# A change to a kernel

A Trainium2 kernel in raw Bass. Each change is traced through the code before it is run; then its result is given, and at the end why.

## The inputs

From the reference program:

~~~python
D_MODEL = 1024
BATCH = 1
SEQ = 256
DEPTH = 2
N_MIXERS = 2
N_HEADS = 16
HEAD_DIM = D_MODEL // N_HEADS
D_ATTN = N_HEADS * HEAD_DIM
DILATED_GROUPS = ((128, 1), (512, 4), (2048, 16))
N_GROUPS = len(DILATED_GROUPS)
BLOCK = 128
D_FF = 7 * D_MODEL // 2
N_EXPERTS = 8
TOP_K = 2
RMS_EPS = 1e-6
kernel_name = 'hybrid_dilated_stickbreaking_moe'
_drawn_inputs = setup_inputs
def setup_inputs(seed: int = 0) -> dict:
    key = jax.random.key(seed)
    ks = jax.random.split(key, 14)
    n_a = (DEPTH + 1) // 2
    n_b = DEPTH // 2
    def w(k, shape, fan_in):
        return jax.random.normal(k, shape, jnp.float32) * (fan_in ** -0.5)
    return {
        'x': jax.random.normal(ks[0], (BATCH, SEQ, D_MODEL), jnp.float32),
        'mix_norm': 1.0 + 0.02 * jax.random.normal(ks[1], (DEPTH, D_MODEL), jnp.float32),
        'ffn_norm': 1.0 + 0.02 * jax.random.normal(ks[2], (DEPTH, D_MODEL), jnp.float32),
        'dil_w_in': w(ks[3], (n_a, D_MODEL, N_GROUPS * 3 * D_ATTN), D_MODEL),
        'dil_w_out': w(ks[4], (n_a, D_ATTN, D_MODEL), D_ATTN),
        'sb_w_qkv': w(ks[5], (n_b, D_MODEL, 3 * D_ATTN), D_MODEL),
        'sb_w_out': w(ks[6], (n_b, D_ATTN, D_MODEL), D_ATTN),
        'ffn_w_gate_up': w(ks[7], (n_a, D_MODEL, 2 * D_FF), D_MODEL),
        'ffn_w_down': w(ks[8], (n_a, D_FF, D_MODEL), D_FF),
        'moe_w_router': w(ks[9], (n_b, D_MODEL, N_EXPERTS), D_MODEL),
        'moe_w_gate_up': w(ks[10], (n_b, N_EXPERTS, D_MODEL, 2 * D_FF), D_MODEL),
        'moe_w_down': w(ks[11], (n_b, N_EXPERTS, D_FF, D_MODEL), D_FF),
        'final_norm': 1.0 + 0.02 * jax.random.normal(ks[12], (D_MODEL,), jnp.float32),
    }
def setup_inputs(seed=0):
    import zlib
    import numpy as np
    out = dict(_drawn_inputs(seed))
    spreads = {}
    factors = {}
    for name, (base, spread) in spreads.items():
        noise = np.random.default_rng([zlib.crc32(name.encode()), seed]).standard_normal(out[name].shape)
        drawn = base * np.exp(spread * noise) if base else spread * noise
        out[name] = __import__('jax').numpy.asarray(drawn.astype(out[name].dtype))
    for name, factor in factors.items():
        out[name] = (out[name] * factor).astype(out[name].dtype)
    return out
~~~

## The kernel

This version passes the check below. Parts that the changes do not touch are left out, as marked.

~~~python
import numpy as np
import concourse.bass as bass
from concourse import mybir
from concourse.alu_op_type import AluOpType as ALU
from contextlib import ExitStack
F32 = mybir.dt.float32
F32R = mybir.dt.float32r
I32 = mybir.dt.int32
ACT = mybir.ActivationFunctionType
AX = mybir.AxisListType
P = 128
T = 256
TT = T // P
D = 1024
KT = D // P
H, DH = 16, 64
G = 3
FF = 3584
NE = 8
# ... lines 20 to 29 stand in the diff
SB_UNITS = 3
OUT_SLABS = 4
FFN_SLABS = 2 * GU_CHUNKS + 2 * DOWN_GROUPS
# ... lines 33 to 39 left out
    def __init__(self, sem, start=0):
        self.sem, self.n, self.turn, self.per = sem, start, None, 0
    def step(self, by=1):
        self.n += by
        return by
# ... lines 45 to 53 left out
    def now(self, back=0):
        v = self.n - back
        return v if self.turn is None else self.turn * self.per + v
# ... lines 57 to 62 left out
def trunk(nc, x, mix_norm, ffn_norm, dil_w_in, dil_w_out, sb_w_qkv, sb_w_out, ffn_w_gate_up, ffn_w_down,
          moe_w_router, moe_w_gate_up, moe_w_down, final_norm, out):
    ctx = ExitStack()
    with ctx:
        at = [nc.sbuf_base + (-nc.sbuf_base) % 64]
        def place(name, shape, dt=F32, offset=None):
            size = int(np.prod(shape[1:])) * 4
            if offset is None:
                offset, at[0] = at[0], at[0] + size + (-size) % 64
            return nc.alloc_sbuf_tensor_at(name, shape, dt, offset=offset)
        raw = place("raw", [P, RAW, SK, SN])
        w_hi = place("w_hi", [P, SPLIT, SK, SN], F32R)
        w_lo = place("w_lo", [P, SPLIT, SK, SN], F32R)
# ... lines 76 to 93 stand in the diff
        region = at[0]
        a_qT = place("a_qT", [P, 2, G, 2 * T])
# ... lines 96 to 105 left out
        at[0] = region
# ... lines 107 to 111 left out
        at[0] = region
# ... lines 113 to 124 left out
        at[0] = region
# ... lines 126 to 131 left out
        yg = place("yg", [P, D])
        pick = place("pick", [P, TT, P])
        pick_w = place("pick_w", [P, TT, P])
# ... lines 135 to 141 stand in the diff
        gate_of = place("gate_of", [P, TT, 2 * NE + 1])
        counts = place("counts", [P, NE])
        most = place("most", [P, 1])
        turns_f = place("turns_f", [P, 1])
        turns_i = place("turns_i", [P, 1], I32)
        ends.append(at[0])
        assert max(ends) <= nc.sbuf_usable_end, (ends, nc.sbuf_usable_end)
        bank = [ctx.enter_context(nc.psum_tensor(f"bank{b}", [P, 512], F32)) for b in range(8)]
        def sem(name):
            return ctx.enter_context(nc.semaphore(name))
        raw_full = [sem(f"raw_full{i}") for i in range(RAW)]
# ... lines 153 to 160 stand in the diff
        s_ssq = sem("ssq_made")
        s_nstep = sem("norm_step")
        s_hn = sem("hn_made")
        s_xT = sem("xT_made")
        s_xhi = sem("xhi_made")
        s_xlo = sem("xlo_made")
        s_qkv = sem("qkv_read")
        s_h = sem("h_made")
# ... lines 169 to 191 left out
        s_olo = sem("o_lo_made")
# ... lines 193 to 201 stand in the diff
        s_clear = sem("cleared")
        s_pick = sem("pick_made")
        s_xg = sem("gathered")
        s_ghi = sem("g_hi_made")
        s_glo = sem("g_lo_made")
        s_msilu = sem("expert_silu_made")
        s_mread = sem("expert_gu_read")
# ... lines 209 to 215 stand in the diff
        s_scat = sem("scattered")
        s_added = sem("added")
# ... lines 218 to 224 stand in the diff
                    self[s] = Count(s, {s_split: RAW, s_free: SPLIT}.get(s, 0))
# ... lines 226 to 237 left out
        def _(sp):
            slabs = Slabs()
            free = Count(s_split)
            def load(src, narrow=False):
                slot, _ = slabs.next()
# ... lines 243 to 260 left out
            def load_down(w):
# ... lines 262 to 268 stand in the diff
            load_out(dil_w_out[0])
# ... lines 270 to 283 left out
            turns = sp.value_load(turns_i[0:1, 0:1], min_val=NE, max_val=2 * NE)
# ... lines 285 to 291 left out
            for n in range(2):
# ... lines 293 to 307 stand in the diff
                nc.gpsimd.memset(negslope[:, hd:hd + 1], -(2.0 ** (-8.0 * (hd + 1) / H)))
# ... lines 309 to 329 left out
            for g in range(G):
                for k0, n, base in ((0, P, 0), (P, T, P)):
                    ins = nc.gpsimd.affine_select(out=dist[:, g, k0:k0 + n], in_=dist[:, g, k0:k0 + n],
# ... lines 333 to 348 stand in the diff
            for c0, n in ((0, T), (T, P)):
# ... lines 350 to 354 left out
            for i in range(H):
# ... lines 356 to 370 stand in the diff
            filled = [Count(s) for s in raw_full]
            done = Count(s_free, SPLIT)
            def hi():
# ... lines 374 to 376 left out
                c[s_free].step()
# ... lines 378 to 387 stand in the diff
                    c[s_xT].step()
                    act.wait_ge(s_xT, c[s_xT].now())
                    nc.scalar.activation(
                        x_hi[:, 2 * b:2 * b + 2].rearrange("p k t -> p (k t)"), bank[b][:, :], ACT.Copy).then_inc(s_xhi, c[s_xhi].step())
            def ahead():
                hi()
            def y_hi_parts():
                c[s_xT].step()
                b = (c[s_xT].n - 1) % 4
# ... lines 397 to 404 stand in the diff
            def keep_unit(dst, scale):
                done.step()
                act.wait_ge(s_free, done.now())
# ... lines 408 to 422 left out
            for q in range(QUARTERS + 1):
                for u in range(DIL_UNITS):
                    if q < QUARTERS:
                        ahead()
                        g, part = divmod(u, 3)
# ... lines 428 to 442 left out
                    if q == QUARTERS and u in (2, 4):
                        ahead()
            y_hi_parts()
# ... lines 446 to 453 stand in the diff
                act.wait_ge(s_free, done.now())
# ... lines 455 to 458 left out
                nc.scalar.activation(f_hi[:, 2 * j:2 * j + 2].rearrange("p a t -> p (a t)"), f_h[:, j % 2],
                                     ACT.Copy).then_inc(s_fhi, 1)
            for j in range(GU_CHUNKS):
                ahead()
                ahead()
                gate(j)
# ... lines 465 to 472 stand in the diff
            def log_part(n):
# ... lines 474 to 502 left out
            for n in range(12, H + 2):
                head_slot(n)
                if n in (12, 13):
                    ahead()
# ... lines 507 to 522 stand in the diff
                    act.wait_ge(s_xg, c[s_xg].now())
# ... lines 524 to 529 stand in the diff
                for f in filled:
                    f.enter(item, 16 * FFN_SLABS // RAW)
                def silu(j):
                    done.step(2)
                    act.wait_ge(s_free, done.now())
# ... lines 535 to 537 left out
                def hidden_hi(j):
                    c[s_mT].step()
                    act.wait_ge(s_mT, c[s_mT].now())
                    nc.scalar.activation(m_hi[:, 2 * j:2 * j + 2].rearrange("p a s -> p (a s)"),
                                                         bank[2 + j % 2][:, 0:256], ACT.Copy).then_inc(s_mhi, c[s_mhi].step())
                for j in range(GU_CHUNKS):
# ... lines 544 to 548 left out
                    if j == 4:
# ... lines 550 to 575 stand in the diff
            done = Count(s_free, SPLIT)
            def lo():
# ... lines 578 to 580 left out
                nc.vector.tensor_tensor(w_lo[:, b], raw[:, a], w_hi[:, b].bitcast(F32),
                                                          ALU.subtract).then_inc(s_split, c[s_split].step())
            n_norm = [0]
            steps = Count(s_nstep)
            def inverse_root():
# ... lines 586 to 614 stand in the diff
                for b in range(4):
                    k = slice(2 * b, 2 * b + 2)
                    c[s_xhi].step()
                    dve.wait_ge(s_xhi, c[s_xhi].now())
# ... lines 619 to 632 stand in the diff
                c[s_xhi].step()
# ... lines 634 to 636 left out
                nc.vector.tensor_tensor(x_lo[:, k].rearrange("p k t -> p (k t)"), bank[(4, 6, 4, 2)[b]][:, :],
                                        x_hi[:, k].rearrange("p k t -> p (k t)").bitcast(F32),
                                        ALU.subtract).then_inc(s_xlo, 1)
            nc.vector.sem_inc(s_split, RAW)
# ... lines 641 to 676 left out
            for q in range(QUARTERS + 1):
                for u in range(DIL_UNITS):
# ... lines 679 to 692 left out
                    if q == QUARTERS and u in (2, 4):
                        ahead()
# ... lines 695 to 703 stand in the diff
                dve.wait_ge(s_silu, j + 1)
                if j >= 2:
                    dve.wait_ge(s_flo, j - 1)
                nc.vector.tensor_tensor(f_h[:, j % 2], f_sg[:, j % 2], bank[4 + 2 * (j % 2) + 1][:, :],
                                        ALU.mult).then_inc(s_gu, 1)
            for j in range(GU_CHUNKS):
# ... lines 710 to 724 stand in the diff
            def head_slot(n):
                if n < H:
# ... lines 727 to 730 left out
                    nc.vector.scalar_tensor_tensor(out=b_sp[:, n % 2], in0=z, scalar=0.0, in1=b_l[:, n % 2],
                                                   op0=ALU.max, op1=ALU.add).then_inc(s_sp, 1)
# ... lines 733 to 751 left out
            for n in range(12, H + 2):
                head_slot(n)
                if n in (12, 13):
# ... lines 755 to 763 stand in the diff
                                    ALU.subtract).then_inc(s_rtlo, 1)
            x_lo_parts()
            route = Count(s_rstep)
            def link(ins):
                ins.then_inc(s_rstep, route.step())
                dve.wait_ge(s_rstep, route.now())
# ... lines 770 to 813 stand in the diff
                    ins = nc.vector.tensor_scalar(pick[:, t], slot_no[:, :], slot_of[:, t, bass.ds(item, 1)], None,
                                                  ALU.is_equal)
                ins.then_inc(s_pick, c[s_pick].step())
            def tokens_lo():
                for b in range(2):
                    k = slice(4 * b, 4 * b + 4)
                    c[s_ghi].step()
                    dve.wait_ge(s_ghi, c[s_ghi].now())
# ... lines 822 to 836 stand in the diff
                    c[s_msilu].step()
                    dve.wait_ge(s_msilu, c[s_msilu].now())
                    dve.wait_ge(s_mT, c[s_mT].now(1 if j >= 2 else 0))
                    nc.vector.tensor_tensor(m_h[:, j % 2], m_sg[:, j % 2], bank[j % 2][:, 256:512],
                                                              ALU.mult).then_inc(s_mread, c[s_mread].step())
                    c[s_mT].step()
                def hidden_lo(j):
# ... lines 844 to 846 left out
                    nc.vector.tensor_tensor(
                        m_lo[:, k].rearrange("p a s -> p (a s)"), bank[2 + j % 2][:, 0:256],
                        m_hi[:, k].rearrange("p a s -> p (a s)").bitcast(F32), ALU.subtract).then_inc(s_mlo, c[s_mlo].step())
                for j in range(GU_CHUNKS):
                    ahead()
                    ahead()
                    hidden(j)
# ... lines 854 to 862 stand in the diff
                            ins = nc.vector.tensor_scalar(pick_w[:, t], slot_no[:, :], slot_of[:, t, bass.ds(item, 1)],
                                                          gate_of[:, t, bass.ds(item, 1)], ALU.is_equal, ALU.mult)
                        ins.then_inc(s_pickw, c[s_pickw].step())
                        c[s_putT].step()
                for kg in range(DOWN_GROUPS):
# ... lines 868 to 874 left out
                    if kg == 3:
# ... lines 876 to 883 stand in the diff
            slabs, c = Slabs(), counts_of()
            split = Count(s_split, RAW)
            def matmul(*a, **k):
                return nc.tensor.matmul(*a, **k)
            def next_slab():
                _, b = slabs.next()
# ... lines 890 to 897 left out
            def wait_tile(k):
                if k % 2 == 0 and new_x[0]:
                    c[s_xlo].step()
                    pe.wait_ge(s_xlo, c[s_xlo].now())
                    new_x[0] -= 1
            new_x = [0]
            def unit(dst, features):
# ... lines 905 to 907 left out
                for k in range(KT):
                    wait_tile(k)
                    for a in range(2):
                        out_ = dst[:, a * T:(a + 1) * T]
                        cols = slice(a * P, (a + 1) * P)
# ... lines 913 to 922 left out
            def out_part(ch, kh, part, banks, xh, xl, parts=2):
# ... lines 924 to 926 left out
                for kl in range(part * SK // parts, (part + 1) * SK // parts):
                    k = kh * SK + kl
                    for t in range(TT):
                        tok = slice(t * P, (t + 1) * P)
# ... lines 931 to 1002 left out
            for q in range(QUARTERS + 1):
                for u in range(DIL_UNITS):
# ... lines 1005 to 1033 left out
                    else:
# ... lines 1035 to 1045 left out
                        if u == 4:
                            pe.wait_ge(s_xlo, 7)
# ... lines 1048 to 1051 left out
            transpose_pair(3, bank[2], plain_tile)
            c[s_xlo].step(4)
# ... lines 1054 to 1060 stand in the diff
                    pe.wait_ge(s_gu, j - 1)
                by_features([bank[4 + 2 * (j % 2) + n] for n in range(2)])
            pe.wait_ge(s_gu, GU_CHUNKS)
            for kg in range(DOWN_GROUPS):
                pe.wait_ge(s_flo, 2 * kg + 2)
                for half in range(2):
                    b = next_slab()
                    for kl in range(SK):
                        k = kg * SK + kl
                        for t in range(TT):
                            tok = slice(t * P, (t + 1) * P)
# ... lines 1072 to 1078 stand in the diff
            def head_slot(n):
# ... lines 1080 to 1120 left out
            banks = ((0, 1), (5, 7))
            for n in range(12, H + 2):
# ... lines 1123 to 1126 left out
                if n in (14, 15):
                    pe.wait_ge(s_olo, 6)
                    out_part(n - 14, 1, 0, banks, y_hi, y_lo)
# ... lines 1130 to 1148 stand in the diff
            matmul(bank[5][:, 0:NE], before[:, :], took[:, 0], start=True, stop=True)
            matmul(bank[5][:, NE:2 * NE], ones[:, :], took[:, 0], start=True, stop=False)
# ... lines 1151 to 1158 stand in the diff
                for b in range(2):
                    for kk in range(4):
                        k = 4 * b + kk
                        for t in range(TT):
# ... lines 1163 to 1177 stand in the diff
                    c[s_mread].step()
                    pe.wait_ge(s_mread, c[s_mread].now())
                    pe.wait_ge(s_mlo, c[s_mlo].now(1 if j >= 2 else 0))
# ... lines 1181 to 1187 left out
                for j in range(GU_CHUNKS):
                    for kh in range(2):
# ... lines 1190 to 1194 left out
                        ins.then_inc(s_free, c[s_free].step())
# ... lines 1196 to 1204 stand in the diff
                        pe.wait_ge(s_added, c[s_added].now())
                        for t in range(TT):
                            ins = nc.tensor.transpose(bank[6][:, t * P:(t + 1) * P], pick_w[:, t], ident[:, :])
                        ins.then_inc(s_putT, c[s_putT].step())
                for kg in range(DOWN_GROUPS):
                    if kg == 1:
# ... lines 1211 to 1217 stand in the diff
                        b = next_slab()
# ... lines 1219 to 1222 left out
                        ins.then_inc(s_free, c[s_free].step())
                    if kg == 3:
# ... lines 1225 to 1235 stand in the diff
    import concourse.bacc as bacc
# ... lines 1237 to 1247 left out
~~~

## The check

Each version is built for the chip and then run in the instruction-level simulator with its race detector on. The run must end, and the outputs must be finite and agree with the reference within bounds. A version can fail by a data race, a semaphore race, a deadlock, NaN or inf, wrong values, a read of memory that it has not written, or a refusal by the build. The simulator fills memory that was never written with NaN and refuses most reads of bytes that still belong to an earlier tile. The race detector takes semaphore waits and drains, with what follows from them, as order. Queue order serves between TensorE's matmuls and transposes, except in the row-tile case below; on another engine it does not order a compute instruction's write after an earlier compute instruction's read, whatever the distance. It also counts as data races, when nothing orders them, two engines on one PSUM bank and 32-partition quadrant, reads included; two matmuls from different row tiles of one tiling mode into one bank and quadrant; and two Pool instructions in which different Q7 cores both read or both write the same 16 partitions, the cores being counted from each operand's start partition. A wait on an engine's compute instruction covers its earlier compute instructions. Most reads of SBUF or PSUM bytes last written under another tensor's name are refused, padding included.

## Change 1, to the kernel above

~~~diff
--- before.py
+++ after.py
@@ -20,10 +20,12 @@
 QUARTERS, QH = 4, 4
 QN = QH * DH
 SEEN = 3 * P
+ROOT_D_BITS = (D.bit_length() - 1) // 2
+assert D == 4 ** ROOT_D_BITS
 EPS = 1e-6
 MASKED = 1e30
 SK, SN = 4, 512
-RAW, SPLIT = 6, 3
+RAW, SPLIT = 7, 3
 GU_CHUNKS = FF // 256
 DOWN_GROUPS = FF // (SK * P)
 DIL_UNITS = 3 * G
@@ -76,18 +78,17 @@
         h = place("h", [P, TT, D])
         hn = place("hn", [P, TT, D])
         x_hi = place("x_hi", [P, KT, T], F32R)
-        x_lo_at = at[0]
         x_lo = place("x_lo", [P, KT, T], F32R)
-        squares = place("squares", [P, TT, D], offset=x_lo_at)
-        gains = place("gains", [P, 2, D])
+        gains = place("gains", [P, D])
         ident = place("ident", [P, P])
         ones = place("ones", [P, P])
         before = place("before", [P, P])
         from_on = place("from_on", [P, P])
         slot_no = place("slot_no", [P, P])
         negslope = place("negslope", [P, H])
-        ssq = place("ssq", [P, TT])
+        ssq = place("ssq", [P, 2, TT])
         rstd = place("rstd", [P, TT])
+        total = place("total", [P, TT])
         mean = place("mean", [P, TT])
         guess = place("guess", [P, TT], I32)
         newton = place("newton", [P, TT])
@@ -135,7 +136,9 @@
         put_w = place("put_w", [P, TT * P])
         w_rt = place("w_rt", [P, KT, NE])
         w_rt2 = place("w_rt2", [P, KT, 2, NE], F32R)
-        names = ["lg", "eq", "cand", "one1", "one2", "lg2", "took", "gate", "tmp", "rev", "rank"]
+        lgT = place("lgT", [2 * NE, T])
+        fold = place("fold", [2 * NE, NE])
+        names = ["cand", "one1", "one2", "lg2", "took", "gate", "tmp", "rev", "rank"]
         r = {n: place("r_" + n, [P, TT, NE]) for n in names}
         small = {n: place("r_" + n, [P, TT]) for n in ["m1", "c1", "m2", "c2", "d", "e", "den", "w1", "w2"]}
         slot_of = place("slot_of", [P, TT, 2 * NE + 1])
@@ -153,8 +156,8 @@
         s_hi = sem("hi_made")
         s_split = sem("split_made")
         s_free = sem("split_free")
-        s_x = sem("x_loaded")
-        s_gain = [sem(f"gain_loaded{i}") for i in range(2)]
+        s_x = [sem(f"x_loaded{t}") for t in range(TT)]
+        s_gain = sem("gain_loaded")
         s_const = sem("const_made")
         s_dint = sem("dint_used")
         s_dmask = sem("dmask_made")
@@ -193,9 +196,12 @@
         s_wrt = sem("router_loaded")
         s_rthi = sem("router_hi_made")
         s_rtlo = sem("router_lo_made")
+        s_lgT = sem("logitsT_made")
+        s_lgTread = sem("logitsT_read")
         s_lg = sem("logits_made")
         s_rstep = sem("route_step")
         s_took = sem("took_made")
+        s_diff = sem("logit_diff_made")
         s_e2 = sem("gate_exp_made")
         s_rank = sem("rank_made")
         s_routed = sem("routed")
@@ -209,7 +215,7 @@
         s_mT = sem("expert_hT_made")
         s_mhi = sem("m_hi_made")
         s_mlo = sem("m_lo_made")
-        s_yread = sem("expert_y_read")
+        s_yread = [sem(f"expert_y_read{half}") for half in range(2)]
         s_pickw = sem("pick_w_made")
         s_putT = sem("put_made")
         s_put = sem("put_read")
@@ -218,7 +224,7 @@
         s_out = sem("out_stored")
         ITEM = {s_hi: FFN_SLABS, s_split: FFN_SLABS, s_free: FFN_SLABS, s_pick: 1, s_xg: 2, s_ghi: 2, s_glo: 2,
                 s_msilu: GU_CHUNKS, s_mread: GU_CHUNKS, s_mT: GU_CHUNKS, s_mhi: GU_CHUNKS,
-                s_mlo: GU_CHUNKS, s_yread: 1, s_pickw: 1, s_putT: 1, s_put: 1, s_scat: 4, s_added: 4}
+                s_mlo: GU_CHUNKS, s_yread[0]: 1, s_yread[1]: 1, s_pickw: 1, s_putT: 1, s_put: 1, s_scat: 4, s_added: 4}
         def counts_of():
             class Counts(dict):
                 def __missing__(self, s):
@@ -262,7 +268,8 @@
                 for kg in range(DOWN_GROUPS):
                     for half in range(2):
                         load(square(w, kg, slice(half * SN, (half + 1) * SN)))
-            sp.dma_start(h[:, :, :], x[0].rearrange("(t p) d -> p t d", p=P)).then_inc(s_x, 16)
+            for t in range(TT):
+                sp.dma_start(h[:, t], x[0, t * P:(t + 1) * P]).then_inc(s_x[t], 16)
             for q in range(QUARTERS):
                 for u in range(DIL_UNITS):
                     load_unit(dil_w_in[0], u * D + q * QN)
@@ -293,15 +300,18 @@
                 slot, _ = slabs.next()
                 sp.wait_ge(s_split, turns * FFN_SLABS + DENSE_SLABS + n + 1)
                 sp.sem_inc(raw_full[slot], 16)
-            sp.wait_ge(s_hn, 10)
-            sp.dma_start(out[0].rearrange("(t p) d -> p t d", p=P), hn[:, :, :]).then_inc(s_out, 16)
-            sp.wait_ge(s_out, 16)
+            for half in range(2):
+                cols = slice(half * SN, (half + 1) * SN)
+                sp.wait_ge(s_hn, 9 + half)
+                sp.dma_start(out[0, :, cols].rearrange("(t p) d -> p t d", p=P), hn[:, :, cols]).then_inc(s_out, 16)
+            sp.wait_ge(s_out, 32)
         @block.gpsimd
         def _(pool):
             def gain(n, row):
-                pool.dma_start(gains[:, n % 2], row.partition_broadcast(P)).then_inc(s_gain[n % 2], 16)
+                if n >= 1:
+                    pool.wait_ge(s_hn, 2 * n)
+                pool.dma_start(gains[:, :], row.partition_broadcast(P)).then_inc(s_gain, 16)
             gain(0, mix_norm[0])
-            gain(1, ffn_norm[0])
             nc.gpsimd.memset(ones[:, :], 1.0)
             nc.gpsimd.memset(ident[:, :], 0.0)
             for hd in range(H):
@@ -333,16 +343,15 @@
                                                   compare_op=ALU.is_ge, fill=MASKED, base=base, pattern=[[-1, n]],
                                                   channel_multiplier=1)
             ins.then_inc(s_dmask, 1)
-            pool.wait_ge(s_hn, 2)
-            gain(2, mix_norm[1])
+            gain(1, ffn_norm[0])
             for j in range(GU_CHUNKS):
                 pool.wait_ge(s_fhi, j + 1)
                 nc.gpsimd.tensor_tensor(f_lo[:, 2 * j:2 * j + 2].rearrange("p a t -> p (a t)"), f_h[:, j % 2],
                                         f_hi[:, 2 * j:2 * j + 2].rearrange("p a t -> p (a t)").bitcast(F32),
                                         ALU.subtract).then_inc(s_flo, 1)
                 if j == 0:
-                    gain(3, ffn_norm[1])
-            pool.wait_ge(s_h, 3)
+                    gain(2, mix_norm[1])
+            pool.wait_ge(s_h, 8)
             nc.gpsimd.memset(keep[:, :], 1.0)
             nc.gpsimd.memset(hide[:, :], 0.0).then_inc(s_const, 1)
             pool.wait_ge(s_const, 3)
@@ -356,15 +365,17 @@
                 pool.wait_ge(s_sp, i + 1)
                 nc.gpsimd.tensor_tensor(b_sp[:, i % 2], b_sp[:, i % 2], keep[:, :], ALU.mult).then_inc(s_spm, 1)
                 if i == 0:
-                    gain(4, final_norm)
-            pool.wait_ge(s_h, 5)
+                    gain(3, ffn_norm[1])
+            pool.wait_ge(s_h, 12)
             pool.dma_start(w_rt[:, :, :].rearrange("p (a k) e -> p a k e", a=2), moe_w_router[0].rearrange("(a p k) e -> p a k e", p=P, k=SK)).then_inc(s_wrt, 16)
             nc.gpsimd.memset(yg[:, :], 0.0)
             nc.gpsimd.memset(slot_of[:, :, :], -1.0)
             nc.gpsimd.memset(gate_of[:, :, :], 0.0)
             nc.gpsimd.iota(r["rev"][:, :, :], [[0, TT], [-1, NE]], base=NE, channel_multiplier=0,
                            allow_small_or_imprecise_dtypes=True)
+            nc.gpsimd.tensor_tensor(fold[:, :], ident[0:2 * NE, 0:NE], ident[0:2 * NE, NE:2 * NE], ALU.add)
             nc.gpsimd.memset(put_w[:, :], 0.0).then_inc(s_clear, 1)
+            gain(4, final_norm)
         @block.scalar
         def _(act):
             slabs, c = Slabs(), counts_of()
@@ -378,10 +389,15 @@
                 act.wait_ge(s_free, c[s_free].now())
                 nc.scalar.activation(w_hi[:, b], raw[:, a], ACT.Copy).then_inc(s_hi, c[s_hi].step())
             c[s_free].n = 0
-            def norm():
-                c[s_ssq].step()
-                for t in range(TT):
-                    ins = nc.scalar.activation(squares[:, t], h[:, t], ACT.Square, accum_out=ssq[:, t:t + 1])
+            def sum_squares(half, t):
+                cols = slice(half * SN, (half + 1) * SN)
+                return nc.scalar.activation(hn[:, t, cols], h[:, t, cols], ACT.Square,
+                                            accum_out=ssq[:, half, t:t + 1])
+            def norm(n):
+                for half in range(2):
+                    for t in range(TT):
+                        act.wait_ge(s_h, (n - 1) * 2 * TT + half * TT + t + 1)
+                        ins = sum_squares(half, t)
                 ins.then_inc(s_ssq, 1)
             def x_hi_parts():
                 for b in range(4):
@@ -397,8 +413,11 @@
                 act.wait_ge(s_xT, c[s_xT].now())
                 nc.scalar.activation(x_hi[:, 2 * b:2 * b + 2].rearrange("p k t -> p (k t)"), bank[(4, 6, 4, 2)[b]][:, :],
                                      ACT.Copy).then_inc(s_xhi, c[s_xhi].step())
-            act.wait_ge(s_x, 16)
-            norm()
+            for t in range(TT):
+                act.wait_ge(s_x[t], 16)
+                for half in range(2):
+                    ins = sum_squares(half, t)
+            ins.then_inc(s_ssq, 1)
             ahead()
             x_hi_parts()
             ahead()
@@ -446,8 +465,7 @@
             ahead()
             ahead()
             done.step(OUT_SLABS)
-            act.wait_ge(s_h, 2)
-            norm()
+            norm(1)
             x_hi_parts()
             def gate(j):
                 done.step(2)
@@ -465,8 +483,7 @@
             for _ in range(2 * DOWN_GROUPS):
                 ahead()
             done.step(2 * DOWN_GROUPS)
-            act.wait_ge(s_h, 3)
-            norm()
+            norm(2)
             x_hi_parts()
             nc.scalar.preload_act_table_set("natural_log_exp_and_others")
             step = Count(s_astep)
@@ -507,16 +524,15 @@
             ahead()
             ahead()
             done.step(OUT_SLABS)
-            act.wait_ge(s_h, 5)
-            norm()
+            norm(3)
             act.wait_ge(s_wrt, 16)
             nc.scalar.activation(w_rt2[:, :, 0], w_rt[:, :, :], ACT.Copy).then_inc(s_rthi, 1)
             x_hi_parts()
-            act.wait_ge(s_took, 1)
+            act.wait_ge(s_lgT, 1)
+            nc.scalar.activation(lgT[:, :], bank[4][0:2 * NE, 0:T], ACT.Copy).then_inc(s_lgTread, 1)
+            act.wait_ge(s_diff, 1)
             nc.scalar.activation(small["e"][:, :], small["d"][:, :], ACT.Exp).then_inc(s_e2, 1)
             nc.scalar.preload_act_table_set("silu_and_others")
-            act.wait_ge(s_routed, 1)
-            turns = act.value_load(turns_i[0:1, 0:1], min_val=NE, max_val=2 * NE)
             def tokens_hi():
                 for b in range(2):
                     c[s_xg].step()
@@ -524,6 +540,8 @@
                     nc.scalar.activation(
                         g_hi[:, 4 * b:4 * b + 4].rearrange("p k s -> p (k s)"), bank[6 + b][:, :], ACT.Copy).then_inc(s_ghi, c[s_ghi].step())
             tokens_hi()
+            act.wait_ge(s_routed, 1)
+            turns = act.value_load(turns_i[0:1, 0:1], min_val=NE, max_val=2 * NE)
             with act.Fori(0, turns) as item:
                 c.enter(ITEM, item)
                 done.enter(item, FFN_SLABS)
@@ -550,26 +568,34 @@
                         c[s_putT].step()
                         act.wait_ge(s_putT, c[s_putT].now())
                         nc.scalar.activation(put_w[:, :], bank[6][:, 0:T], ACT.Copy).then_inc(s_put, c[s_put].step())
+                def keep_y(half):
+                    done.step()
+                    act.wait_ge(s_free, done.now())
+                    nc.scalar.activation(yg[:, half * SN:(half + 1) * SN], bank[4 + half][:, :],
+                                         ACT.Copy).then_inc(s_yread[half], c[s_yread[half]].step())
+                done.step(2 * DOWN_GROUPS - 2)
                 for kg in range(DOWN_GROUPS):
                     ahead()
+                    if kg == DOWN_GROUPS - 1:
+                        keep_y(0)
                     ahead()
                     if kg == 0:
                         hidden_hi(GU_CHUNKS - 1)
                     if kg == 3:
                         tokens_hi()
-                done.step(2 * DOWN_GROUPS)
-                act.wait_ge(s_free, done.now())
-                for n in range(2):
-                    ins = nc.scalar.activation(yg[:, n * SN:(n + 1) * SN], bank[4 + n][:, :], ACT.Copy)
-                ins.then_inc(s_yread, c[s_yread].step())
+                    if kg == DOWN_GROUPS - 1:
+                        keep_y(1)
                 c.leave(ITEM, turns, {s_hi, s_free, s_mread, s_msilu, s_mT, s_mhi, s_putT, s_put, s_xg,
-                                      s_ghi, s_yread})
+                                      s_ghi, *s_yread})
                 done.leave(turns)
                 for f in filled:
                     f.leave(turns)
-            c[s_added].step(4)
-            act.wait_ge(s_added, c[s_added].now())
-            norm()
+            for half in range(2):
+                for t in range(TT):
+                    c[s_added].step()
+                    act.wait_ge(s_added, c[s_added].now())
+                    ins = sum_squares(half, t)
+            ins.then_inc(s_ssq, 1)
         @block.vector
         def _(dve):
             slabs, c = Slabs(), counts_of()
@@ -586,29 +612,31 @@
                 def link(ins):
                     ins.then_inc(s_nstep, steps.step())
                     dve.wait_ge(s_nstep, steps.now())
-                link(nc.vector.tensor_scalar(mean[:, :], ssq[:, :], 1.0 / D, EPS, ALU.mult, ALU.add))
-                link(nc.vector.tensor_scalar(guess[:, :], mean[:, :].bitcast(I32), 1, None, ALU.logical_shift_right))
-                link(nc.vector.tensor_scalar(rstd[:, :].bitcast(I32), guess[:, :], -1.0, float(0x5F3759DF), ALU.mult,
-                                             ALU.add))
+                link(nc.vector.scalar_tensor_tensor(out=total[:, :], in0=ssq[:, 0], scalar=D * EPS, in1=ssq[:, 1],
+                                                    op0=ALU.add, op1=ALU.add))
+                nc.vector.tensor_scalar(mean[:, :], total[:, :], -0.5 / D, None, ALU.mult)
+                link(nc.vector.tensor_scalar(guess[:, :], total[:, :].bitcast(I32), 1, None, ALU.logical_shift_right))
+                link(nc.vector.tensor_scalar(rstd[:, :].bitcast(I32), guess[:, :], -1.0,
+                                             float(0x5F3759DF + (ROOT_D_BITS << 23)), ALU.mult, ALU.add))
                 for _ in range(3):
                     for t in range(TT):
                         ins = nc.vector.scalar_tensor_tensor(
                             out=newton[:, t:t + 1], in0=rstd[:, t:t + 1], scalar=mean[:, t:t + 1],
                             in1=rstd[:, t:t + 1], op0=ALU.mult, op1=ALU.mult)
                     link(ins)
-                    link(nc.vector.tensor_scalar(newton[:, :], newton[:, :], -0.5, 1.5, ALU.mult, ALU.add))
-                    link(nc.vector.tensor_tensor(rstd[:, :], rstd[:, :], newton[:, :], ALU.mult))
+                    link(nc.vector.scalar_tensor_tensor(out=rstd[:, :], in0=newton[:, :], scalar=1.5, in1=rstd[:, :],
+                                                        op0=ALU.add, op1=ALU.mult))
             def norm():
                 n = n_norm[0]
                 n_norm[0] += 1
                 dve.wait_ge(s_ssq, n + 1)
                 inverse_root()
-                dve.wait_ge(s_gain[n % 2], 16 * (n // 2 + 1))
+                dve.wait_ge(s_gain, 16 * (n + 1))
                 for half in range(2):
                     cols = slice(half * SN, (half + 1) * SN)
                     for t in range(TT):
                         ins = nc.vector.scalar_tensor_tensor(out=hn[:, t, cols], in0=h[:, t, cols],
-                                                             scalar=rstd[:, t:t + 1], in1=gains[:, n % 2, cols],
+                                                             scalar=rstd[:, t:t + 1], in1=gains[:, cols],
                                                              op0=ALU.mult, op1=ALU.mult)
                     ins.then_inc(s_hn, 1)
             def x_lo_parts():
@@ -619,14 +647,13 @@
                     nc.vector.tensor_tensor(x_lo[:, k].rearrange("p k t -> p (k t)"), bank[b][:, :],
                                             x_hi[:, k].rearrange("p k t -> p (k t)").bitcast(F32),
                                             ALU.subtract).then_inc(s_xlo, 1)
-            def add_chunk(ch, *second):
+            def add_chunk(ch, banks):
                 done.step()
                 dve.wait_ge(s_free, done.now())
+                cols = slice(ch * SN, (ch + 1) * SN)
                 for t in range(TT):
-                    cols = slice(ch * SN, (ch + 1) * SN)
-                    ins = nc.vector.tensor_tensor(h[:, t, cols], h[:, t, cols],
-                                                  bank[((0, 1), second)[ch][t]][:, :], ALU.add)
-                ins.then_inc(s_h, 1)
+                    nc.vector.tensor_tensor(h[:, t, cols], h[:, t, cols], bank[banks[t]][:, :],
+                                            ALU.add).then_inc(s_h, 1)
             def ahead():
                 lo()
             def y_lo_parts():
@@ -695,9 +722,9 @@
             y_lo_parts()
             ahead()
             done.step(QUARTERS * DIL_UNITS + OUT_SLABS - 2)
-            add_chunk(0, 4, 6)
+            add_chunk(0, (0, 1))
             ahead()
-            add_chunk(1, 4, 6)
+            add_chunk(1, (4, 6))
             norm()
             x_lo_parts()
             def gated(j):
@@ -710,15 +737,12 @@
                 ahead()
                 ahead()
                 gated(j)
-            for _ in range(2 * DOWN_GROUPS):
+            for _ in range(2 * DOWN_GROUPS - 1):
                 ahead()
-            done.step(FFN_SLABS)
-            dve.wait_ge(s_free, done.now())
-            for t in range(TT):
-                for n in range(2):
-                    cols = slice(n * SN, (n + 1) * SN)
-                    ins = nc.vector.tensor_tensor(h[:, t, cols], h[:, t, cols], bank[2 * t + n][:, :], ALU.add)
-            ins.then_inc(s_h, 1)
+            done.step(FFN_SLABS - 2)
+            add_chunk(0, (0, 2))
+            ahead()
+            add_chunk(1, (1, 3))
             norm()
             x_lo_parts()
             dve.wait_ge(s_const, 7)
@@ -755,9 +779,9 @@
                     ahead()
             ahead()
             done.step(QUARTERS * SB_UNITS + OUT_SLABS - 2)
-            add_chunk(0, 5, 7)
+            add_chunk(0, (0, 1))
             ahead()
-            add_chunk(1, 5, 7)
+            add_chunk(1, (5, 7))
             norm()
             dve.wait_ge(s_rthi, 1)
             nc.vector.tensor_tensor(w_rt2[:, :, 1], w_rt[:, :, :], w_rt2[:, :, 0].bitcast(F32),
@@ -770,44 +794,33 @@
             def over_experts(v):
                 return v[:, :].unsqueeze(2).to_broadcast([P, TT, NE])
             def first_of_max(lg, m, cand1, one):
-                link(nc.vector.tensor_reduce(small[m][:, :], r[lg][:, :, :], AX.X, ALU.max))
-                link(nc.vector.tensor_tensor(r["eq"][:, :, :], r[lg][:, :, :], over_experts(small[m]), ALU.is_equal))
-                link(nc.vector.tensor_tensor(r["cand"][:, :, :], r["eq"][:, :, :], r["rev"][:, :, :], ALU.mult))
+                link(nc.vector.tensor_reduce(small[m][:, :], lg, AX.X, ALU.max))
+                for t in range(TT):
+                    ins = nc.vector.scalar_tensor_tensor(out=r["cand"][:, t], in0=lg[:, t],
+                                                         scalar=small[m][:, t:t + 1], in1=r["rev"][:, t],
+                                                         op0=ALU.is_equal, op1=ALU.mult)
+                link(ins)
                 link(nc.vector.tensor_reduce(small[cand1][:, :], r["cand"][:, :, :], AX.X, ALU.max))
-                link(nc.vector.tensor_tensor(r[one][:, :, :], r["rev"][:, :, :], over_experts(small[cand1]),
-                                             ALU.is_equal))
+                return nc.vector.tensor_tensor(r[one][:, :, :], r["rev"][:, :, :], over_experts(small[cand1]),
+                                               ALU.is_equal)
             dve.wait_ge(s_clear, 1)
             dve.wait_ge(s_lg, 1)
-            halves = bank[4][:, 0:2 * TT * NE].rearrange("p (t a e) -> p t a e", t=TT, a=2)
-            link(nc.vector.tensor_copy(r["tmp"][:, :, :], halves[:, :, 1]))
-            link(nc.vector.tensor_tensor(r["lg"][:, :, :], halves[:, :, 0], r["tmp"][:, :, :], ALU.add))
-            first_of_max("lg", "m1", "c1", "one1")
+            logits = bank[6][:, 0:TT * NE].rearrange("p (t e) -> p t e", t=TT)
+            link(first_of_max(logits, "m1", "c1", "one1"))
             link(nc.vector.scalar_tensor_tensor(out=r["lg2"][:, :, :], in0=r["one1"][:, :, :], scalar=-3e38,
-                                                in1=r["lg"][:, :, :], op0=ALU.mult, op1=ALU.add))
-            first_of_max("lg2", "m2", "c2", "one2")
-            link(nc.vector.tensor_tensor(small["d"][:, :], small["m2"][:, :], small["m1"][:, :], ALU.subtract))
+                                                in1=logits, op0=ALU.mult, op1=ALU.add))
+            link(first_of_max(r["lg2"][:, :, :], "m2", "c2", "one2"))
             nc.vector.tensor_tensor(r["took"][:, :, :], r["one1"][:, :, :], r["one2"][:, :, :],
                                     ALU.add).then_inc(s_took, 1)
-            dve.wait_ge(s_e2, 1)
-            link(nc.vector.tensor_scalar(small["den"][:, :], small["e"][:, :], 1.0, None, ALU.add))
-            link(nc.vector.reciprocal(small["w1"][:, :], small["den"][:, :]))
-            link(nc.vector.tensor_tensor(small["w2"][:, :], small["w1"][:, :], small["e"][:, :], ALU.mult))
-            link(nc.vector.tensor_tensor(r["gate"][:, :, :], r["one1"][:, :, :], over_experts(small["w1"]), ALU.mult))
-            link(nc.vector.tensor_tensor(r["tmp"][:, :, :], r["one2"][:, :, :], over_experts(small["w2"]), ALU.mult))
-            for n in range(2):
-                link(nc.vector.tensor_tensor(gate_of[:, :, n * NE:(n + 1) * NE], r["gate"][:, :, :], r["tmp"][:, :, :],
-                                             ALU.add))
+            nc.vector.tensor_tensor(small["d"][:, :], small["m2"][:, :], small["m1"][:, :],
+                                    ALU.subtract).then_inc(s_diff, 1)
+            dve.wait_ge(s_took, 1)
             dve.wait_ge(s_rank, 1)
             rank = bank[5][:, 0:TT * NE].rearrange("p (t e) -> p t e", t=TT)
             link(nc.vector.scalar_tensor_tensor(out=r["rank"][:, :, :], in0=rank, scalar=1.0, in1=r["took"][:, :, :],
                                                 op0=ALU.add, op1=ALU.mult))
+            nc.vector.tensor_scalar(slot_of[:, :, NE:2 * NE], r["rank"][:, :, :], -1.0 - P, None, ALU.add)
             link(nc.vector.tensor_scalar(slot_of[:, :, 0:NE], r["rank"][:, :, :], -1.0, None, ALU.add))
-            link(nc.vector.tensor_scalar(slot_of[:, :, NE:2 * NE], r["rank"][:, :, :], -1.0 - P, None, ALU.add))
-            link(nc.vector.tensor_reduce(most[:, :], bank[5][:, TT * NE:TT * NE + NE], AX.X, ALU.max))
-            link(nc.vector.tensor_scalar(turns_f[:, :], most[:, :], float(P), float(NE), ALU.is_gt, ALU.mult))
-            nc.vector.tensor_scalar(turns_i[:, :], turns_f[:, :], float(NE), None, ALU.add).then_inc(s_routed, 1)
-            dve.wait_ge(s_routed, 1)
-            turns = dve.value_load(turns_i[0:1, 0:1], min_val=NE, max_val=2 * NE)
             def pick_tokens(item):
                 dve.wait_ge(s_xg, c[s_xg].now())
                 for t in range(TT):
@@ -822,15 +835,30 @@
                     nc.vector.tensor_tensor(
                         g_lo[:, k].rearrange("p k s -> p (k s)"), bank[6 + b][:, :],
                         g_hi[:, k].rearrange("p k s -> p (k s)").bitcast(F32), ALU.subtract).then_inc(s_glo, c[s_glo].step())
-            def add_expert(t):
-                for n in range(2):
-                    cols = slice(n * SN, (n + 1) * SN)
+            def add_expert(half, banks):
+                cols = slice(half * SN, (half + 1) * SN)
+                for t in range(TT):
                     c[s_scat].step()
                     dve.wait_ge(s_scat, c[s_scat].now())
-                    nc.vector.tensor_tensor(h[:, t, cols], h[:, t, cols], bank[6 + n][:, :], ALU.add).then_inc(s_added, c[s_added].step())
+                    nc.vector.tensor_tensor(h[:, t, cols], h[:, t, cols], bank[banks[t]][:, :],
+                                            ALU.add).then_inc(s_added, c[s_added].step())
             pick_tokens(0)
             c[s_xg].step(2)
+            link(nc.vector.tensor_reduce(most[:, :], bank[5][:, TT * NE:TT * NE + NE], AX.X, ALU.max))
+            link(nc.vector.tensor_scalar(turns_f[:, :], most[:, :], float(P), float(NE), ALU.is_gt, ALU.mult))
+            nc.vector.tensor_scalar(turns_i[:, :], turns_f[:, :], float(NE), None, ALU.add).then_inc(s_routed, 1)
             tokens_lo()
+            dve.wait_ge(s_e2, 1)
+            link(nc.vector.tensor_scalar(small["den"][:, :], small["e"][:, :], 1.0, None, ALU.add))
+            link(nc.vector.reciprocal(small["w1"][:, :], small["den"][:, :]))
+            link(nc.vector.tensor_tensor(small["w2"][:, :], small["w1"][:, :], small["e"][:, :], ALU.mult))
+            link(nc.vector.tensor_tensor(r["gate"][:, :, :], r["one1"][:, :, :], over_experts(small["w1"]), ALU.mult))
+            link(nc.vector.tensor_tensor(r["tmp"][:, :, :], r["one2"][:, :, :], over_experts(small["w2"]), ALU.mult))
+            for n in range(2):
+                link(nc.vector.tensor_tensor(gate_of[:, :, n * NE:(n + 1) * NE], r["gate"][:, :, :], r["tmp"][:, :, :],
+                                             ALU.add))
+            dve.wait_ge(s_routed, 1)
+            turns = dve.value_load(turns_i[0:1, 0:1], min_val=NE, max_val=2 * NE)
             with dve.Fori(0, turns) as item:
                 c.enter(ITEM, item)
                 def hidden(j):
@@ -854,9 +882,9 @@
                     if j >= 1:
                         hidden_lo(j - 1)
                     if j == 1:
-                        add_expert(0)
+                        add_expert(0, (6, 7))
                     if j == 2:
-                        add_expert(1)
+                        add_expert(1, (6, 7))
                     if j == 3:
                         dve.wait_ge(s_putT, c[s_putT].now())
                         for t in range(TT):
@@ -876,8 +904,8 @@
                         tokens_lo()
                 c.leave(ITEM, turns, {s_hi, s_split, s_pick, s_xg, s_ghi, s_glo, s_msilu, s_mT, s_mread, s_mhi, s_mlo,
                                       s_scat, s_added, s_putT, s_pickw})
-            add_expert(0)
-            add_expert(1)
+            add_expert(0, (6, 7))
+            add_expert(1, (0, 1))
             norm()
         @block.tensor
         def _(pe):
@@ -1054,7 +1082,7 @@
             pe.wait_ge(s_xlo, c[s_xlo].now())
             for ch in range(2):
                 out_part(ch, 1, 1, banks, x_hi, x_lo)
-            pe.wait_ge(s_h, 2)
+            pe.wait_ge(s_h, 4)
             transpose_x(adjacent_tile)
             for j in range(GU_CHUNKS):
                 if j >= 2:
@@ -1072,7 +1100,7 @@
                             ins = three(bank[2 * t + half][:, :], (f_hi[:, k, tok], f_lo[:, k, tok]),
                                         (w_hi[:, b, kl], w_lo[:, b, kl]), start=k == 0, stop=k == FF // P - 1)
                     ins.then_inc(s_free, c[s_free].step())
-            pe.wait_ge(s_h, 3)
+            pe.wait_ge(s_h, 8)
             transpose_x(plain_tile)
             def head_part(tile, n, tok):
                 return tile[(n % 2) * DH:(n % 2 + 1) * DH, n // 2, tok]
@@ -1130,19 +1158,20 @@
             pe.wait_ge(s_olo, H // 2)
             for ch in range(2):
                 out_part(ch, 1, 1, banks, y_hi, y_lo)
-            pe.wait_ge(s_h, 5)
+            pe.wait_ge(s_h, 12)
             transpose_x(adjacent_tile)
-            new_x[0] = 0
-            c[s_xlo].step(4)
-            pe.wait_ge(s_xlo, c[s_xlo].now())
             pe.wait_ge(s_rtlo, 1)
+            for k in range(KT):
+                wait_tile(k)
+                for part, xx in enumerate((x_hi, x_lo)):
+                    ins = matmul(bank[4][0:2 * NE, 0:T], w_rt2[:, k].rearrange("p a e -> p (a e)"), xx[:, k],
+                                 start=k == 0 and part == 0, stop=k == KT - 1 and part == 1)
+            ins.then_inc(s_lgT, 1)
+            pe.wait_ge(s_clear, 1)
+            pe.wait_ge(s_lgTread, 1)
             for t in range(TT):
-                tok = slice(t * P, (t + 1) * P)
-                for k in range(KT):
-                    for part, xx in enumerate((x_hi, x_lo)):
-                        ins = matmul(bank[4][:, 2 * t * NE:2 * (t + 1) * NE], xx[:, k, tok],
-                                     w_rt2[:, k].rearrange("p a e -> p (a e)"),
-                                     start=k == 0 and part == 0, stop=k == KT - 1 and part == 1)
+                ins = matmul(bank[6][:, t * NE:(t + 1) * NE], lgT[:, t * P:(t + 1) * P], fold[:, :], start=True,
+                             stop=True)
             ins.then_inc(s_lg, 1)
             pe.wait_ge(s_took, 1)
             took = r["took"]
@@ -1151,8 +1180,6 @@
             matmul(bank[5][:, NE:2 * NE], before[:, :], took[:, 1], start=False, stop=True)
             matmul(bank[5][:, 2 * NE:3 * NE], ones[:, :], took[:, 0], start=True, stop=False)
             matmul(bank[5][:, 2 * NE:3 * NE], ones[:, :], took[:, 1], start=False, stop=True).then_inc(s_rank, 1)
-            pe.wait_ge(s_routed, 1)
-            turns = pe.value_load(turns_i[0:1, 0:1], min_val=NE, max_val=2 * NE)
             def gather():
                 c[s_pick].step()
                 pe.wait_ge(s_pick, c[s_pick].now())
@@ -1163,15 +1190,17 @@
                             ins = matmul(bank[6 + b][:, kk * P:(kk + 1) * P], hn[:, t, adjacent_tile(k)], pick[:, t],
                                          start=t == 0, stop=t == TT - 1)
                     ins.then_inc(s_xg, c[s_xg].step())
-            def scatter(t):
-                if t == 0:
-                    pe.wait_ge(s_yread, c[s_yread].now())
-                for n in range(2):
-                    pe.wait_ge(s_added, c[s_added].now())
-                    matmul(bank[6 + n][:, :], put_w[:, t * P:(t + 1) * P],
-                                            yg[:, n * SN:(n + 1) * SN], start=True, stop=True).then_inc(s_scat, c[s_scat].step())
+            def scatter(half, banks):
+                pe.wait_ge(s_yread[half], c[s_yread[half]].now())
+                for t in range(TT):
+                    if banks[t] >= 6:
+                        pe.wait_ge(s_added, c[s_added].now())
+                    matmul(bank[banks[t]][:, :], put_w[:, t * P:(t + 1) * P], yg[:, half * SN:(half + 1) * SN],
+                           start=True, stop=True).then_inc(s_scat, c[s_scat].step())
                 c[s_added].step(2)
             gather()
+            pe.wait_ge(s_routed, 1)
+            turns = pe.value_load(turns_i[0:1, 0:1], min_val=NE, max_val=2 * NE)
             with pe.Fori(0, turns) as item:
                 c.enter(ITEM, item)
                 def transpose_hidden(j):
@@ -1196,9 +1225,9 @@
                     if j >= 1:
                         transpose_hidden(j - 1)
                     if j == 1:
-                        scatter(0)
+                        scatter(0, (6, 7))
                     if j == 2:
-                        scatter(1)
+                        scatter(1, (6, 7))
                     if j == 4:
                         c[s_pickw].step()
                         pe.wait_ge(s_pickw, c[s_pickw].now())
@@ -1211,7 +1240,7 @@
                         transpose_hidden(GU_CHUNKS - 1)
                     if kg == 0:
                         pe.wait_ge(s_mlo, c[s_mlo].now(GU_CHUNKS - 3))
-                        pe.wait_ge(s_yread, c[s_yread].now())
+                        pe.wait_ge(s_yread[1], c[s_yread[1]].now())
                     else:
                         pe.wait_ge(s_mlo, c[s_mlo].now(GU_CHUNKS - 2 * kg - 2))
                     for half in range(2):
@@ -1225,11 +1254,12 @@
                         c[s_put].step()
                         pe.wait_ge(s_put, c[s_put].now())
                         gather()
-                c[s_yread].step()
+                for y in s_yread:
+                    c[y].step()
                 c.leave(ITEM, turns, {s_split, s_free, s_glo, s_mread, s_mlo, s_mT, s_scat, s_added, s_pickw,
-                                      s_putT, s_put, s_pick, s_xg, s_yread})
-            scatter(0)
-            scatter(1)
+                                      s_putT, s_put, s_pick, s_xg, *s_yread})
+            scatter(0, (6, 7))
+            scatter(1, (0, 1))
 _INS = ["x", "mix_norm", "ffn_norm", "dil_w_in", "dil_w_out", "sb_w_qkv", "sb_w_out", "ffn_w_gate_up", "ffn_w_down",
         "moe_w_router", "moe_w_gate_up", "moe_w_down", "final_norm"]
 def kernel(**inputs):
~~~

### Trace

1. The hunks in order.
- Constants: `ROOT_D_BITS`; `RAW` 6→7.
- Buffers: `squares` is removed, `gains` becomes [P,D], `ssq` [P,2,TT], `total` is new; `lgT` and `fold` are added, `r["lg"]` and `r["eq"]` dropped.
- Semaphores: `s_x` per token tile, one `s_gain`, `s_lgT`, `s_lgTread`, `s_diff`, `s_yread` per half.
- SP: x loaded in two DMAs, out stored in two.
- Pool: `gain` waits on `s_hn`; the `s_h` thresholds become 8 and 12; `fold` is made; `gain(4)` goes last.
- ACT: squares go into `hn` by half and tile; `lgT` copy; `tokens_hi` before the turns load; `keep_y`.
- DVE: Newton rewritten, `add_chunk` by banks, routing reordered, `add_expert` by half.
- PE: `s_h` 4/8/12, transposed router on bank 4 and fold on bank 6, `scatter` by half, the last on banks 0 and 1.

2. `RAW` = 7. FFN_SLABS = 28+14 = 42, and 42/7 = 6, so `16 * FFN_SLABS // RAW` = 96 is exact. Dense slabs: 36+4+42+12+4 = 98 = 14·7, so the slot at loop entry is static, and 42 keeps it so each turn. `nc.vector.sem_inc(s_split, RAW)` gives 7. Slab i is loaded at `s_split` ≥ i+1, and slab i−7's split raises it to 7+(i−7)+1 = i+1. The tail's `turns * FFN_SLABS + DENSE_SLABS + n + 1` is the same formula. The seventh slab costs 8192 bytes a partition, `gains` returns 4096 and `lgT` takes 1024. The total cannot be formed because placements are left out.

3. Squares in `hn`. Does ACT overwrite `hn` while PE still reads it? `norm(1)` waits for `s_h` 1, 2, 3, 4. `add_chunk` raises `s_h` once per t, chunk outer, which is ACT's half/t order. The add waited on `s_free` from a PE slab issued after the transposes of `hn`, and a wait covers earlier instructions. `norm(2)` uses 5..8, `norm(3)` 9..12. After the loop, `s_added` at 4·turns+1 follows a scatter issued after the last gather. DVE writes `hn` only past `s_ssq`, put on ACT's last square. The next round's writes to `ssq` follow an `s_h` or `s_added` from DVE later than its linked read. Closed.

4. `gains` with one buffer. `gain(n)` waits `s_hn` ≥ 2n: 2, 4, 6, 8. Each norm raises `s_hn` twice, so norm n−1 has finished reading. DVE waits 16(n+1), and successive DMAs are separated by that wait. Could Pool block something DVE needs first? `gain(2)` sits past the first `s_fhi`, after norm 1; `gain(3)` past the first `s_sp`, after norm 2; `gain(4)` follows the `s_clear` memset. No cycle appears.

5. The root. total = ssq0 + 1024·1e-6 + ssq1; mean = −total/2048. The bit constant adds 5<<23, a factor 32 = √1024, so the seed approximates 1/√(total/1024). Newton: r·mean·r = −0.5·m·r², then (that + 1.5)·r. `mean` has no link of its own, but the following link on `guess` covers it. The value is right.

6. `add_chunk` in the dense FFN. PE writes `bank[2 * t + half]`, so half 0 is banks (0,2) and half 1 banks (1,3), as passed. `done` takes 40, then 41 and 42; slab 41 (counted from one) is half 0 of the last group. Banks 1 and 3 are being written while 0 and 2 are read, so no bank is shared. Does holding one `ahead` back starve PE? The 28+13 earlier calls already cover slab 41. PE's later waits on 4, 8 and 12 cover all four adds.

7. Router. `w_rt2[:, k]` [128,16] is stationary and `xx[:, k]` [128,256] moving, out [16,256] on bank 4, start only at k=0 part 0. `wait_tile` waits at k = 0, 2, 4, 6, replacing the removed `step(4)` and wait. `transpose_x` setting `new_x` to four is on unseen lines; the removed reset to 0 agrees with that. ACT copies under `s_lgT`, and PE waits `s_lgTread`. `fold` rows j and 8+j both carry a one in column j, which sums the halves. Pool writes `fold` before the `s_clear` memset, which PE awaits; its region's old readers ended before `s_h` 12. Both fold matmuls start and stop, so clearing bits loses nothing.

8. DVE reads logits from bank 6. Each instruction has one PSUM tensor input: `in0=lg[:, t]` against SBUF `rev`, then `in1=logits` against `one1`. The Trainium skill's PSUM page allows at most one for VectorE. Could gather overwrite bank 6 early? It waits `s_pick`, issued after linked later steps. `took` is awaited by DVE itself before the rank step; the unlinked upper half of `slot_of` is covered by the next link.

9. Startup order. DVE picks, makes `turns_i`, then runs `tokens_lo`, which waits on ACT's `s_ghi`. ACT reaches that after `s_diff`, already issued, and after `s_xg`; PE's gather needs only `s_pick`. No engine waits backwards. `most` reads bank 5 before `s_routed`, and PE enters the loop only after `s_routed`. `gate_of` is written by DVE with links before the loop.

10. `keep_y`. In a turn, `done` has 28 from `silu`, then 12 → 40, `keep_y(0)` 41, `keep_y(1)` 42. At the last group, does ACT wait before preparing slab 41? The two-slab lead, visible in the tail's two dummy grants, means slabs 41 and 42 were split earlier. Bank 4 is read while PE works on the other half; the matmul's bank line is left out, but the former copy took halves from `bank[4 + n]`. PE's `s_yread[1]` wait before kg 0 covers both copies, since half 1 is later on ACT.

11. Scatter. First trip: `s_yread` 0, `s_added` 0, zero `put_w` and `yg`. Half 1 waits for two adds on banks 6 and 7. A middle turn waits 4·item and 4·item+2. After the loop, half 0 waits 4·turns; half 1 uses banks 0 and 1 with no `s_added` wait. Are those banks still read? `transpose_hidden` awaited `s_mread` for every chunk through 13, and that DVE read itself waited `s_msilu`, so both readers are done. The final gather's reads of banks 6 and 7 by `tokens_lo` precede DVE's split of the late slabs that PE consumed.

12. Output. Half DMAs wait `s_hn` 9 and 10, and only the full total 32 is awaited. DVE writes other columns meanwhile. The Trainium skill's DMA page warns against waiting on a partial count of a shared semaphore; no such wait exists here.

13. No fault was found. The riskiest new access is the last scatter into banks 0 and 1 without `s_added`, closed by `pe.wait_ge(s_mread, c[s_mread].now())`. Space for the seventh raw slab remains unsummed. The forecast is a pass.

Verdict before the run: it passes the check (chance of passing: 82 in 100).

### Result

The version passed the check.

## Why change 1 passed

A near version failed with a semaphore race:

~~~text
SemaphoreRace: Activation (I-1202) waits for semaphore $110 x_loaded >= 16, which can be met by SP (I-135) (incremented it to 16) and also by SP (I-136) (incremented it to 32): on hardware the wait may pass after either.
~~~

From that version to this one (the hunks that bear on the fault; 7 others are left out):

~~~diff
--- before.py
+++ after.py
@@ -157,5 +157,5 @@
         s_split = sem("split_made")
         s_free = sem("split_free")
-        s_x = sem("x_loaded")
+        s_x = [sem(f"x_loaded{t}") for t in range(TT)]
         s_gain = sem("gain_loaded")
         s_const = sem("const_made")
@@ -270,5 +270,5 @@
                         load(square(w, kg, slice(half * SN, (half + 1) * SN)))
             for t in range(TT):
-                sp.dma_start(h[:, t], x[0, t * P:(t + 1) * P]).then_inc(s_x, 16)
+                sp.dma_start(h[:, t], x[0, t * P:(t + 1) * P]).then_inc(s_x[t], 16)
             for q in range(QUARTERS):
                 for u in range(DIL_UNITS):
@@ -415,5 +415,5 @@
                                      ACT.Copy).then_inc(s_xhi, c[s_xhi].step())
             for t in range(TT):
-                act.wait_ge(s_x, 16 * (t + 1))
+                act.wait_ge(s_x[t], 16)
                 for half in range(2):
                     ins = sum_squares(half, t)
~~~

The place most easily broken is the start. x now arrives in two DMAs, and ACT begins squaring tile 0 before both need have landed. Here each DMA has its own semaphore, `.then_inc(s_x[t], 16)`, and ACT waits `act.wait_ge(s_x[t], 16)`. Only one DMA can meet each wait, so 16 means that the tile's data is all in. DVE reads `h` in its first norm only past `s_ssq`, which follows both waits.

The near version put both DMAs on a single `s_x` and waited `16 * (t + 1)`. The message names that first wait, `x_loaded >= 16`, which SP's I-135 (to 16) and I-136 (to 32) can each meet. The rule comes from the message, and the DMA skill page gives the same hazard: a DMA's engines finish independently, so increments of a second DMA in flight can fill the count before the first has landed. On a chip the near version could then read unloaded bytes of `h` (not run there).

The former kernel was safe with one `s_x` because one DMA loaded all of x. The paired output DMAs still share `s_out`, but the only wait asks for the full 32. The 7 other hunks between the two versions are not printed; the message names only the wait on `x_loaded`.

The trace in hindsight. The forecast was right. The deciding risk was barely traced: `s_x` per tile appears only in step 1's list, and no later step tests the wait on it. Step 12 does state the rule that decides the near version, a partial count on a shared semaphore, but applies it to `s_out` alone, where 32 is 2 × 16. Step 2's 42, 98 and 96 recount correctly, as do step 6's 40, 41, 42 and step 4's 2, 4, 6, 8. Step 7's `new_x` value and the bank line in step 10 rest on left-out lines, and step 10's two-slab lead is inferred. The pass settles the unsummed space in step 13.

To carry over. When one DMA is split into several so that a consumer can start on the first part, check that each partial wait has a semaphore which only its own DMA increments, or that every increment it does not count is ordered after the wait or after the increments it counts; while the parts are in flight together, a shared one supports only a wait for the full total.
